# A change to a kernel

A Trainium2 kernel in raw Bass. Each change is traced through the code before it is run; then its result is given, and at the end why.

## The inputs

From the reference program:

~~~python
D_MODEL = 1024
BATCH = 1
SEQ = 256
DEPTH = 1
D_MIX = D_MODEL
GLA_HEADS = 4
GLA_HEAD_V = (D_MIX // 2) // GLA_HEADS
GLA_HEAD_K = GLA_HEAD_V // 2
GLA_GATE_RANK = 16
GLA_GATE_TAU = 16.0
GLA_CHUNK = 64
MOBA_HEADS = 4
MOBA_HEAD_DIM = (D_MIX - GLA_HEADS * GLA_HEAD_V) // MOBA_HEADS
MOBA_BLOCK = 256
MOBA_TOPK = 3
MOBA_QUERY_GROUP = 8
ROPE_THETA = 10000.0
D_FF = -(-8 * D_MODEL // (3 * 256)) * 256
EPS = 1e-6
GLA_QK = GLA_HEADS * GLA_HEAD_K
GLA_V = GLA_HEADS * GLA_HEAD_V
MOBA_W = MOBA_HEADS * MOBA_HEAD_DIM
IN_SIZES = (GLA_QK, GLA_QK, GLA_V, GLA_V, GLA_GATE_RANK, MOBA_W, MOBA_W, MOBA_W)
IN_OFFSETS = tuple(int(o) for o in np.cumsum((0,) + IN_SIZES))
D_IN_PROJ = IN_OFFSETS[-1]
kernel_name = "hymba_gla_moba_hybrid_block"
_drawn_inputs = setup_inputs
def setup_inputs(seed: int = 0) -> dict:
    key = jax.random.key(seed)
    ks = jax.random.split(key, 16)
    f32 = jnp.float32
    nrm = lambda k, shape, fan: jax.random.normal(k, shape, f32) * (fan ** -0.5)
    gain = lambda k, shape: 1.0 + 0.02 * jax.random.normal(k, shape, f32)
    x = jax.random.normal(ks[0], (BATCH, SEQ, D_MODEL), f32)
    offsets = jax.random.randint(ks[1], (BATCH, 1), 0, 1024, dtype=jnp.int32)
    positions = (offsets + jnp.arange(SEQ, dtype=jnp.int32)[None, :]).astype(jnp.int32)
    return {
        "x": x,
        "positions": positions,
        "norm1_gain": gain(ks[2], (DEPTH, D_MODEL)),
        "w_in": nrm(ks[3], (DEPTH, D_MODEL, D_IN_PROJ), D_MODEL),
        "w_gate_up": nrm(ks[4], (DEPTH, GLA_GATE_RANK, GLA_QK), GLA_GATE_RANK),
        "b_gate": 0.1 * jax.random.normal(ks[5], (DEPTH, GLA_QK), f32),
        "gla_out_gain": gain(ks[6], (DEPTH, GLA_HEAD_V)),
        "moba_out_gain": gain(ks[7], (DEPTH, MOBA_HEAD_DIM)),
        "w_out": nrm(ks[8], (DEPTH, D_MIX, D_MODEL), D_MIX),
        "norm2_gain": gain(ks[9], (DEPTH, D_MODEL)),
        "w_ffn_gate": nrm(ks[10], (DEPTH, D_MODEL, D_FF), D_MODEL),
        "w_ffn_up": nrm(ks[11], (DEPTH, D_MODEL, D_FF), D_MODEL),
        "w_ffn_down": nrm(ks[12], (DEPTH, D_FF, D_MODEL), D_FF),
        "final_norm_gain": gain(ks[13], (D_MODEL,)),
    }
def setup_inputs(seed=0):
    import zlib
    import numpy as np
    out = dict(_drawn_inputs(seed))
    spreads = {}
    factors = {'b_gate': 3.565,
     'gla_out_gain': 7.518,
     'moba_out_gain': 4.533,
     'norm2_gain': 4.757,
     'final_norm_gain': 2.75}
    for name, (base, spread) in spreads.items():
        noise = np.random.default_rng([zlib.crc32(name.encode()), seed]).standard_normal(out[name].shape)
        drawn = base * np.exp(spread * noise) if base else spread * noise
        out[name] = __import__('jax').numpy.asarray(drawn.astype(out[name].dtype))
    for name, factor in factors.items():
        out[name] = (out[name] * factor).astype(out[name].dtype)
    return out
~~~

## The kernel

This version passes the check below. Parts that the changes do not touch are left out, as marked.

~~~python
from contextlib import ExitStack
import numpy as np
import concourse.bass as bass
from concourse import mybir
P = 128
SEQ, D = 256, 1024
T = SEQ // P
KC = D // P
HEADS = 4
DV = 128
DK = 64
PAIRS = HEADS // 2
MID = P // 2
RANK = 16
TAU = 16.0
QK = HEADS * DK
W = HEADS * DV
HALF = DV // 2
D_FF = 2816
EPS = 1e-6
ROPE_THETA = 10000.0
GQK, GV, GR, LOW, MQ, MK, MV = np.cumsum([0, 2 * QK, W, W, RANK, W, W]).tolist()
BLOCKS = (GQK, MQ, MK, MV, GV, GR)
FF = 256
PHASES = D_FF // FF
UNIT = 2048
RAW, RING = 3, 6
IN_UNITS, OUT_UNITS = 2 * len(BLOCKS), 4
EARLY = 2
# ... lines 30 to 36 stand in the diff
QUADS = P // SQUARE
TURNED, MOVED = (0, 1), (2, 3)
GLA_TILES = 4 * PAIRS + PAIRS
MOBA_TILES = T * HEADS
X2T_BANKS = (3, 2)
X3_PARTS = ((0, 0, 512), (0, 512, 1024), (1, 0, 512), (1, 512, 768), (1, 768, 1024))
LAST_BANKS = (2, 0)
ROOT_D = float(D) ** -0.5
OUT1_DVE = ((0, 384), (384, 704))
OUT1_ACT = (704, 1024)
MASKED = -3.0e38
PI_BELOW = float(np.nextafter(np.float32(np.pi), np.float32(0)))
MAGIC = 1.5 * 2.0 ** 23
NORM1_ROW, NORM2_ROW, GLA_ROW, MOBA_ROW, GAIN_ROWS = 0, KC, 2 * KC, 2 * KC + 1, 2 * KC + 2
TWO_PI_BITS, TWO_PI_SCALE = 0x6487ED5110B4611A62633145C, 96
# ... lines 52 to 63 left out
def build_block(nc, x, positions, norm1_gain, w_in, w_gate_up, b_gate, gla_out_gain, moba_out_gain,
# ... lines 65 to 69 left out
    with ExitStack() as ctx:
        def sb(name, shape, dt=f32):
            return ctx.enter_context(nc.sbuf_tensor(name, [P, *shape], dt))
        def sem(name):
            return ctx.enter_context(nc.semaphore(name))
        acc = ctx.enter_context(nc.psum_tensor("acc", [P, 4, 512], f32))
        aux = ctx.enter_context(nc.psum_tensor("aux", [P, 4, 512], f32))
        raw = sb("raw", [RAW, UNIT])
        w_hi = sb("w_hi", [RING, UNIT], f32r)
        w_lo = sb("w_lo", [RING, UNIT], f32r)
        x_sb = sb("x_sb", [T, D])
        aT_hi = sb("aT_hi", [KC, SEQ], f32r)
        aT_lo = sb("aT_lo", [KC, SEQ], f32r)
        pT_hi = sb("pT_hi", [2, SEQ], f32r)
        pT_lo = sb("pT_lo", [2, SEQ], f32r)
# ... lines 85 to 94 left out
        low_raw = sb("low_raw", [KC, RANK])
        w_up = sb("w_up", [QK])
# ... lines 97 to 106 left out
        l2_h = sb("l2_h", [2 * HEADS])
        rstd_h = sb("rstd_h", [2, 2 * HEADS])
        lowT = sb("lowT", [SEQ])
        glaT = sb("glaT", [GLA_TILES, P])
        state = sb("state", [HEADS, DV])
        row_max = sb("row_max", [2 * HEADS])
        neg_max = sb("neg_max", [2 * HEADS])
        row_sum = sb("row_sum", [2 * HEADS])
        gv = sb("gv", [T, W])
        mv = sb("mv", [T, W])
        reuse_a = sb("reuse_a", [1024])
        reuse_b = sb("reuse_b", [1024])
        reuse_c = sb("reuse_c", [1536])
        reuse_d = sb("reuse_d", [1024])
        reuse_e = sb("reuse_e", [2048])
# ... lines 122 to 128 stand in the diff
        freq_row = reuse_c[0:1, 2 * P:2 * P + HALF]
        freq_col = reuse_c[0:HALF, 3 * P:3 * P + 1]
        freq = acc[:, 3, P:P + HALF]
        warm = w_lo[:, RING - 1, 0:SEQ]
        gain_rows = reuse_d[:, 0:P]
        other_rows = reuse_d[:, P:2 * P]
        gain_f = reuse_a[:, :]
        gqk = reuse_a[:, :].rearrange("p (t n) -> p t n", t=T)
        o_gla = reuse_a[:, :].rearrange("p (t h v) -> p t h v", t=T, h=HEADS)
        soft = reuse_b[:, 0:512].rearrange("p (t n) -> p t n", t=T)
        log_a = reuse_b[:, 512:1024].rearrange("p (t n) -> p t n", t=T)
        log_hi = pT_hi[:, :, :].rearrange("p k s -> p (k s)")
        log_lo = pT_lo[:, :, :].rearrange("p k s -> p (k s)")
        a_gla = reuse_b[:, :].rearrange("p (t h s) -> p t h s", t=T, h=HEADS)
        q_mid, k_mid = (reuse_c[:, 512 * i:512 * i + 512].rearrange("p (t n) -> p t n", t=T) for i in range(2))
        q_cum, k_end = (reuse_c[:, 1024 + QK * i:1024 + QK * (i + 1)] for i in range(2))
        gla_rows = reuse_c[:, 0:GLA_TILES * P].rearrange("p (n c i) -> p c n i", c=QUADS, i=SQUARE)
        gla_squares = reuse_f[:, 0:GLA_TILES * P].rearrange("p (c n i) -> p c n i", c=QUADS, i=SQUARE)
# ... lines 147 to 151 left out
        gla_headsT = reuse_b[:, :].rearrange("p (t h s) -> p t h s", t=T, h=HEADS)
        head_squares_sb = reuse_c[:, 0:1024].rearrange("p (t c h i) -> p t c h i", t=T, c=QUADS, i=SQUARE)
        m_raw = reuse_d[:, :].rearrange("p (t h d) -> p t h d", t=T, h=HEADS)
        o_moba = m_raw
        m_flat = reuse_d[:, :].rearrange("p (t n) -> p t n", t=T)
# ... lines 157 to 159 left out
        m_columns = reuse_a[:, :].rearrange("p (c n i) -> p c n i", c=QUADS, i=SQUARE)
        mT_q = reuse_f[:, 0:1024].rearrange("p (t h s) -> p t h s", t=T, h=HEADS)
        mT_k = reuse_f[:, 1024:2048].rearrange("p (h s) -> p h s", h=HEADS)
        m_rows = reuse_e[:, 0:1024].rearrange("p (n c i) -> p c n i", c=QUADS, i=SQUARE)
        m_squares = reuse_c[:, 0:1024].rearrange("p (c n i) -> p c n i", c=QUADS, i=SQUARE)
        probT = reuse_f[:, 0:1536].rearrange("p (b h q) -> p b h q", b=3, h=HEADS)
        silu_r = reuse_f[:, 0:1024].rearrange("p (t h v) -> p t h v", t=T, h=HEADS)
        x2T_left = reuse_b[:, :].rearrange("p (t k s) -> p t k s", t=T, k=4)
        x2_squares = reuse_d[:, :].rearrange("p (t c k i) -> p t c k i", t=T, c=QUADS, i=SQUARE)
# ... lines 169 to 172 left out
        low_loaded = sem("low_loaded")
# ... lines 174 to 178 left out
        up_loaded = sem("up_loaded")
# ... lines 180 to 183 left out
        pos_ready = sem("pos_ready")
        freq_in_psum = sem("freq_in_psum")
        freq_ready = sem("freq_ready")
        gain_f_loaded = sem("gain_f_loaded")
        raw_loaded = [sem(f"raw_loaded_{s}") for s in range(RAW)]
        out_stored = sem("out_stored")
        consts_built = sem("consts_built")
        ident_built = sem("ident_built")
        pool_seq = sem("pool_seq")
        act_seq = sem("act_seq")
        dve_seq = sem("dve_seq")
        gains_in_psum = sem("gains_in_psum")
        gains_ready = sem("gains_ready")
        xT_in_psum = sem("xT_in_psum")
        xT_hi_ready = sem("xT_hi_ready")
# ... lines 199 to 206 stand in the diff
        unit_used = sem("unit_used")
        ss_ready = sem("ss_ready")
        rstd_ready = sem("rstd_ready")
        rstd_h_ready = sem("rstd_h_ready")
        ms_h_ready = sem("ms_h_ready")
        angles_ready = sem("angles_ready")
        sin_ready = sem("sin_ready")
        tile0_in_psum = sem("tile0_in_psum")
        block_ready = sem("block_ready")
        rotated = sem("rotated")
        lowT_ready = sem("lowT_ready")
        logits_in_psum = sem("logits_in_psum")
        logits_ready = sem("logits_ready")
        soft_ready = sem("soft_ready")
# ... lines 221 to 282 left out
        m_moves = nc.dram_tensor("m_moves", (P, QUADS, MOBA_TILES * SQUARE), f32).ap()
        block = ctx.enter_context(nc.Block())
        @block.sync
        def _(sp):
            def load_first(n):
                sp.dma_start(raw[:, n // 4, (n % 4) * 512:(n % 4 + 1) * 512],
                             w_in[0, n * P:(n + 1) * P, BLOCKS[0]:BLOCKS[0] + 512]).then_inc(first_loaded[n], 16)
            for t in range(T):
                sp.dma_start(x_sb[:, t, :], x[0, t * P:(t + 1) * P, :]).then_inc(x_loaded[t], 16)
            for n in range(KC):
                load_first(n)
            def load_unit(slot, parts):
                for dst, src in parts:
                    sp.dma_start(dst, src).then_inc(raw_loaded[slot], 16)
            def rows_unit(slot, w, row, n_rows, col, width):
                buf = raw[:, slot, :].rearrange("p (k n) -> p k n", k=n_rows)
                half = n_rows // 2
                load_unit(slot, [(buf[:, h * half:(h + 1) * half, :],
                                  w[row + h * half * P:row + (h + 1) * half * P, col:col + width]
                                  .rearrange("(k p) n -> p k n", p=P)) for h in range(2)])
            def gate_up_unit(slot, j, h):
                buf = raw[:, slot, :].rearrange("p (k w n) -> p k w n", k=4, w=2)
                rows = slice(4 * P * h, 4 * P * (h + 1))
                load_unit(slot, [(buf[:, :, g, :], w[0, rows, bass.ds(j * FF, FF)].rearrange("(k p) n -> p k n", p=P))
                                 for g, w in enumerate((w_ffn_gate, w_ffn_up))])
            def down_unit(slot, j):
                buf = raw[:, slot, :].rearrange("p (k n) -> p k n", k=2)
                load_unit(slot, [(buf[:, k, :], w_ffn_down[0, bass.ds(j * FF + k * P, P), :]) for k in range(2)])
            def raw_free(u):
                if isinstance(u, int) and u < RAW + EARLY:
                    sp.wait_ge(first_lo_ready, 4 * (u - RAW + 1))
                else:
                    sp.wait_ge(lo_ready, u - RAW - EARLY + 1)
            sp.dma_start(low_raw[:, :, :], w_in[0, :, LOW:LOW + RANK].rearrange("(k p) n -> p k n", p=P)).then_inc(low_loaded, 16)
            for u in range(EARLY, RAW):
                rows_unit(u, w_in[0], (u % 2) * 4 * P, 4, BLOCKS[u // 2], 512)
            for row, n_rows, src in ((NORM2_ROW, KC, norm2_gain.rearrange("l (k p) -> (l k) p", p=P)),
# ... lines 320 to 327 stand in the diff
                    raw_free(u)
                    rows_unit(u % RAW, w_in[0], (u % 2) * 4 * P, 4, BLOCKS[u // 2], 512)
            def squares_out(ready, n, moves, squares, moved):
                sp.wait_ge(ready, n)
                sp.dma_start(moves, squares.rearrange("p c n i -> p c (n i)")).then_inc(moved, 16)
            def columns_back(moved, moves, columns, landed):
                sp.wait_ge(moved, 16)
                for c in range(QUADS):
                    sp.dma_start(columns[SQUARE * c:SQUARE * (c + 1)].rearrange("p g n i -> p g (n i)"),
                                 moves[:, c, :].rearrange("(g j) n -> j g n", g=QUADS)).then_inc(landed, 16)
            in_units(RAW, 11)
            squares_out(m_squares_ready, 1, m_moves, m_squares, m_moved_out)
            columns_back(m_moved_out, m_moves, m_columns, m_columns_back)
            in_units(11, IN_UNITS)
            for n in range(OUT_UNITS):
# ... lines 343 to 354 left out
            sp.wait_ge(x2_ready, 2 * T)
            sp.dma_start(gain_f, final_norm_gain.unsqueeze(0).to_broadcast([P, D])).then_inc(gain_f_loaded, 16)
            with sp.Fori(0, LOOPED) as i:
# ... lines 358 to 362 left out
            for ready, n, t, (lo, hi) in ((out0_left_ready, 1, 0, (0, 512)), (out0_right_ready, 1, 0, (512, D)),
                                          (out1_by_dve, 1, 1, OUT1_DVE[0]), (out1_by_dve, 2, 1, OUT1_DVE[1])):
                sp.wait_ge(ready, n)
                sp.dma_start(out[0, t * P:(t + 1) * P, lo:hi], out_sb[:, t, lo:hi]).then_inc(out_stored, 16)
            sp.wait_ge(out_stored, 16 * 5)
        @block.gpsimd
        def _(pool):
# ... lines 370 to 377 left out
            nc.gpsimd.memset(w_up[:, :], 0.0).then_inc(up_zeroed, 1)
# ... lines 379 to 389 left out
                nc.gpsimd.affine_select(out=dst, in_=tri, compare_op=ALU.is_ge, fill=0.0, base=0,
                                        pattern=[[1, P]], channel_multiplier=-1)
            nc.gpsimd.affine_select(out=tri_rest[:, :], in_=rest, compare_op=ALU.is_ge, fill=0.0, base=-1,
                                    pattern=[[-1, P]], channel_multiplier=1)
            diagonal = causal[:, P:2 * P]
            then(nc.gpsimd.affine_select(out=diagonal, in_=diagonal, compare_op=ALU.is_ge, fill=MASKED, base=0,
                                         pattern=[[-1, P]], channel_multiplier=1))
            nc.gpsimd.memset(tri_mid[0:MID, MID:P].bitcast(f32), 0.0)
            before_mid = tri_mid[0:MID, 0:MID].bitcast(f32)
            then(nc.gpsimd.memset(before_mid, -1.0 / TAU))
            nc.gpsimd.affine_select(out=tri_mid[0:MID, 0:MID], in_=before_mid, compare_op=ALU.is_ge, fill=0.0, base=-1,
                                    pattern=[[-1, MID]], channel_multiplier=1).then_inc(consts_built, 1)
            pool.wait_ge(consts_built, 1)
            def wide_rstd(norm, t):
                pool.wait_ge(ss_ready, norm * T + t + 1)
# ... lines 405 to 413 stand in the diff
            nc.gpsimd.memset(reuse_b[:, :], 0.0).then_inc(a_zeroed, 1)
            for group in range(2):
                pool.wait_ge(ms_h_ready, group + 1)
                nc.gpsimd.tensor_tensor(rstd_h[:, group, :], ms_h[:, group, :], minus_half[:, :],
                                        ALU.pow).then_inc(rstd_h_ready, 1)
            for t in range(T):
                wide_rstd(1, t)
            for n, (t, lo, hi) in enumerate(X3_PARTS[:3]):
                pool.wait_ge(x3_sums_ready, n + 1)
                last = nc.gpsimd.tensor_scalar(ms_f[:, n:n + 1], ss_f[:, n:n + 1], ms_f[:, n - 1:n] if lo else EPS, None, ALU.add)
                if t == 1:
                    last.then_inc(ms_first_ready, 1)
                else:
                    then(last)
                if hi == D:
# ... lines 429 to 433 left out
        def _(pe):
            def product(dst, k, t, right_hi, right_lo, first, last, left_hi=aT_hi, left_lo=aT_lo):
                tok = slice(t * P, (t + 1) * P)
# ... lines 437 to 442 left out
            def weights(slot, width, k, lo=0, hi=None):
                hi = width if hi is None else hi
                return (w_hi[:, slot, k * width + lo:k * width + hi], w_lo[:, slot, k * width + lo:k * width + hi])
            def warm_up(n):
                for _ in range(n):
                    nc.tensor.matmul(acc[:, 2, 0:SEQ], warm[:, 0:P], warm, start=True, stop=True)
# ... lines 449 to 451 left out
            def x_transposed(t, banks):
                for bank in banks:
                    for k in (2 * bank, 2 * bank + 1):
                        last = nc.tensor.transpose(aux[:, bank, (k % 2) * SEQ + t * P:(k % 2) * SEQ + (t + 1) * P],
# ... lines 456 to 461 left out
            nc.tensor.transpose(acc[:, 3, NORM1_ROW:NORM1_ROW + KC], gain_rows[0:KC, :],
                                ident[0:KC, 0:KC]).then_inc(gains_in_psum, 1)
# ... lines 464 to 470 left out
            nc.tensor.transpose(freq, freq_col.to_broadcast([HALF, P]), ident[0:HALF, 0:HALF]).then_inc(freq_in_psum, 1)
            pe.wait_ge(pos_cast, 1)
            nc.tensor.transpose(acc[:, 3, KC:KC + T], pos_rows, ident[0:T, 0:T]).then_inc(pos_in_psum, 1)
            def first_row(k):
                right_hi, right_lo = weights(k // 4, 512, k % 4)
                toks = [slice(t * P, (t + 1) * P) for t in range(T)]
                pe.wait_ge(xT_hi_ready, k + 1)
                pe.wait_ge(first_hi_ready, k) if k else pe.wait_ge(row0_hi_ready, 1)
                for t in range(T):
                    nc.tensor.matmul(acc[:, t, :], aT_hi[:, k, toks[t]], right_hi, start=k == 0, stop=False)
                pe.wait_ge(first_lo_ready, k + 1)
                for t in range(T):
                    nc.tensor.matmul(acc[:, t, :], aT_hi[:, k, toks[t]], right_lo, start=False, stop=False)
                pe.wait_ge(xT_lo_ready, k + 1)
                for t in range(T):
                    last = nc.tensor.matmul(acc[:, t, :], aT_lo[:, k, toks[t]], right_hi, start=False, stop=k == KC - 1)
                    if k == KC - 1 and t == 0:
                        last.then_inc(tile0_in_psum, 1)
                if k % 4 == 3:
                    last.then_inc(unit_used, 1)
            def other_gains():
                pe.wait_ge(gains_ready, 1)
                pe.wait_ge(rows_loaded, 48)
# ... lines 494 to 507 stand in the diff
                unit_ready(u)
                if b >= 2 and h == 0:
                    pe.wait_ge(block_ready, 2 * (b - 1))
                for t in range(T):
                    for k in range(4):
                        last = product(acc[:, 2 * (b % 2) + t, :], 4 * h + k, t, *weights(u % RING, 512, k),
                                       h == 0 and k == 0, h == 1 and k == 3)
                    if h == 1 and t == 0:
                        last.then_inc(tile0_in_psum, 1)
                    if t == 0:
                        for step in midway:
                            step()
                last.then_inc(unit_used, 1)
            def transposes(bank, blocks):
                for n, src in enumerate(blocks):
                    last = nc.tensor.transpose(aux[:, bank, n * P:(n + 1) * P], src, ident[:, :])
# ... lines 524 to 530 stand in the diff
            def cumulate():
                pe.wait_ge(log_a_ready, 1)
                pe.wait_ge(consts_built, 1)
                nc.tensor.matmul(aux[:, 2, :], tri_mid[:, :], log_hi, start=True, stop=False)
                nc.tensor.matmul(aux[:, 2, :], tri_mid[:, :], log_lo, start=False, stop=True)
                for t, tri in enumerate((tri_rest, tri_cum)):
                    cols, dst = slice(t * QK, (t + 1) * QK), slice((1 - t) * QK, (2 - t) * QK)
                    nc.tensor.matmul(aux[:, 3, dst], tri[:, :], log_hi[:, cols], start=True, stop=False)
                    last = nc.tensor.matmul(aux[:, 3, dst], tri[:, :], log_lo[:, cols], start=False, stop=True)
                last.then_inc(cum_in_psum, 1)
            def moba_k_transposed():
                pe.wait_ge(rotated, 2)
                for n, bank in enumerate((3, 0)):
                    transposes(bank, [m_rot[:, 1, t, h, :] for h in (2 * n, 2 * n + 1)
                                      for t in range(T)]).then_inc(mT_in_psum, 1)
            def gla_scores():
                pe.wait_ge(glaT_ready, 1)
                for t in range(T):
                    for pair in range(PAIRS):
                        col = (t * PAIRS + pair) * P
                        for par in range(2):
                            rows = slice(par * DK, (par + 1) * DK)
                            n = t * PAIRS + pair
# ... lines 554 to 556 left out
            def moba_scores():
# ... lines 558 to 565 left out
                for h in range(HEADS):
                    last = nc.tensor.matmul(aux[:, 2 + h // 2, (h % 2) * SEQ:(h % 2 + 1) * SEQ], mT_q[:, 1, h, :],
# ... lines 568 to 584 left out
            def gla_updates():
                pe.wait_ge(block_ready, 10)
                pe.wait_ge(gla_ops_ready, 4)
                for pair in range(PAIRS):
                    for par in range(2):
                        h, rows = 2 * pair + par, slice(par * DK, (par + 1) * DK)
                        cols = slice(h * DV, (h + 1) * DV)
# ... lines 592 to 594 left out
            def gla_outputs():
                pe.wait_ge(a_ready, 2)
                pe.wait_ge(states_ready, 2)
                for t in range(T):
                    for h in range(HEADS):
                        cols = slice(h * DV, (h + 1) * DV)
# ... lines 601 to 606 left out
            def heads_transposed(group, banks):
                for t, bank in enumerate(banks):
                    n = 2 * group + t
                    pe.wait_ge(heads_ready, n + 1)
                    o = (o_moba, o_gla)[group]
                    transposes(bank, [o[:, t, h, :] for h in range(HEADS)]).then_inc(headsT_in_psum, 1)
            def out_product(t, group, n):
                for k in range(4):
                    u = IN_UNITS + 2 * group + k // 2
                    last = product(acc[:, 2 * t + n, :], group * HEADS + k, t,
                                   *weights(u % RING, D, k % 2, 512 * n, 512 * n + 512),
                                   group == 0 and k == 0, group == 1 and k == 3)
                    if t == 1 and n == 1 and k % 2:
                        last.then_inc(unit_used, 1)
                if group == 1 and not (t == 1 and n == 1):
                    last.then_inc(mixed_in_psum, 1)
            def x2_right_transposed(t):
                pe.wait_ge(x2_ready, 2 * t + 2)
                transposes(X2T_BANKS[t], [x_sb[:, t, k * P:(k + 1) * P] for k in range(4, KC)]).then_inc(x2T_in_psum, 1)
# ... lines 626 to 637 left out
            def down_part(slot, t, lo_col, hi_col, first=False, last=False, ks=(0, 1), stop=False):
                left = (aT_hi, aT_lo) if last else (pT_hi, pT_lo)
                n = lo_col // 512
                for k in ks:
                    ins = product(acc[:, 2 * t + n, lo_col - 512 * n:hi_col - 512 * n], k, t,
                                  *weights(slot, D, k, lo_col, hi_col), first and k == 0, (last or stop) and k == 1, *left)
# ... lines 644 to 653 left out
            def gate_up_phase(u, slot, parity):
                for h in range(2):
                    unit_ready(u + h)
                    for t in range(T):
                        gate_up((slot + h) % RING, h, t, parity)
            def ffn_phase(j, u, slot, parity, first=False):
                gate_up_phase(u, slot, parity)
                unit_ready(u + 2)
                down((slot + 2) % RING, j, first=first)
# ... lines 663 to 665 left out
            for k in range(KC):
# ... lines 667 to 689 left out
            for t in range(T):
                for h in range(2):
                    unit_ready(PHASE0 + h)
                    pe.wait_ge(x2T_hi_ready, t * KC + h * 4 + 4)
                    pe.wait_ge(x2T_lo_ready, t * KC + h * 4 + 4)
                    gate_up((PHASE0 + h) % RING, h, t, 0)
# ... lines 696 to 703 left out
            before, final = (u + 2) % RING, (UNITS - 1) % RING
# ... lines 705 to 713 left out
            for t, lo, hi in X3_PARTS[:2]:
                down_part(final, t, lo, hi, last=True).then_inc(down_in_psum, 1)
            down_part(before, 1, 512, D, stop=True).then_inc(partial_in_psum, 1)
            down_part(final, *X3_PARTS[2], last=True).then_inc(down_in_psum, 1)
            for bank, (t, lo, hi) in zip(LAST_BANKS, X3_PARTS[3:]):
                for k in range(2):
                    last = product(aux[:, bank, 0:hi - lo], k, t, *weights(final, D, k, lo, hi), k == 0, k == 1, aT_hi, aT_lo)
                last.then_inc(down_in_psum, 1)
        @block.scalar
        def _(act):
# ... lines 724 to 728 left out
            act.dma_start(gain_rows[0:KC, :], norm1_gain.rearrange("l (k p) -> (l k) p", p=P)).then_inc(norm1_loaded, 16)
# ... lines 730 to 732 left out
            def split_as(slot, fills, used=None):
# ... lines 734 to 736 left out
                nc.scalar.copy(w_hi[:, slot % RING, :], raw[:, slot % RAW, :]).then_inc(hi_ready, 1)
            def split(u):
                split_as(u, fill(u), u - RING + 1 if u >= RING else None)
# ... lines 740 to 749 left out
                    nc.scalar.activation(dst[:, t], acc[:, 2 * (b % 2) + t, :], ACT.Copy,
                                         scale=rstd[:, 0, t:t + 1]).then_inc(block_ready, 1)
            def take_xT(chunks):
                for k in chunks:
                    act.wait_ge(xT_in_psum, k // 2 + 1)
                    nc.scalar.mul(aT_hi[:, k, :], aux[:, k // 2, (k % 2) * SEQ:(k % 2 + 1) * SEQ],
                                  gains[:, NORM1_ROW + k:NORM1_ROW + k + 1]).then_inc(xT_hi_ready, 1)
            def split_first(n):
                act.wait_ge(first_loaded[n], 16)
                cols = slice((n % 4) * 512, (n % 4 + 1) * 512)
                nc.scalar.copy(w_hi[:, n // 4, cols], raw[:, n // 4, cols]).then_inc(first_hi_ready, 1)
            act.wait_ge(gains_ready, 1)
            take_xT((0, 1))
            for n in range(1, KC):
# ... lines 764 to 771 stand in the diff
            split(3)
            take_block(0, gqk)
            split(4)
            act.wait_ge(logits_ready, 1)
            then(nc.scalar.activation(soft, log_a, ACT.Abs))
            then(nc.scalar.activation(soft, soft, ACT.Exp, scale=-1.0))
            nc.scalar.activation(soft, soft, ACT.Ln, bias=one[:, :]).then_inc(soft_ready, 1)
            act.wait_ge(low_in_psum, 1)
            split(5)
            nc.scalar.preload_act_table(ACT.Exp)
            split(6)
            act.wait_ge(cum_in_psum, 1)
            nc.scalar.activation(reuse_c[:, 0:512], aux[:, 2, :], ACT.Exp)
            nc.scalar.activation(reuse_c[:, 512:1024], aux[:, 2, :], ACT.Exp, scale=-1.0)
            nc.scalar.activation(reuse_c[:, 1024:1536], aux[:, 3, :], ACT.Exp).then_inc(cum_exp_ready, 1)
            act.wait_ge(angles_ready, 1)
            act.wait_ge(consts_built, 1)
            nc.scalar.activation(sin_t[:, :, :], ang.rearrange("p (t d) -> p t d", t=T), ACT.Sin)
            nc.scalar.activation(cos_t[:, :, :], sin_arg.rearrange("p (t d) -> p t d", t=T), ACT.Sin,
                                 bias=half_pi[:, :], scale=-1.0).then_inc(sin_ready, 1)
            split(7)
            nc.scalar.preload_act_table(ACT.Exp)
            take_block(1, m_flat)
            split(8)
            def move_gla(pairs):
                for g, c in pairs:
                    last = nc.scalar.copy(glaT[SQUARE * c:SQUARE * (c + 1), :, SQUARE * g:SQUARE * (g + 1)],
                                          gla_squares[SQUARE * g:SQUARE * (g + 1), c, :, :])
                return last
            moves = [(g, c) for g in range(QUADS) for c in range(QUADS)]
# ... lines 802 to 809 left out
            nc.scalar.copy(mT_k[:, 0:2, :], aux[:, 3, :].rearrange("p (h s) -> p h s", h=2)).then_inc(mT_by_act, 1)
            split(9)
            take_block(3, mv)
            act.wait_ge(m_columns_back, 16 * QUADS)
            nc.scalar.copy(mT_q.rearrange("p t h (g i) -> p (t h) g i", g=QUADS),
# ... lines 815 to 825 left out
            for b in range(2):
                act.wait_ge(probT_in_psum, b + 1)
                nc.scalar.copy(probT[:, b, :, :], aux[:, b, :].rearrange("p (h q) -> p h q", h=HEADS)).then_inc(probT_by_act, 1)
# ... lines 829 to 837 left out
            def take_headsT(group, banks):
                row = (MOBA_ROW, GLA_ROW)[group]
                base = group * HEADS
                for t, bank in enumerate(banks):
                    act.wait_ge(headsT_in_psum, 2 * group + t + 1)
                    nc.scalar.mul(aT_hi[:, base:base + HEADS, t * P:(t + 1) * P],
# ... lines 844 to 858 left out
            def move_heads(t, groups):
                act.wait_ge(heads_turned, t + 1)
                for g in groups:
                    for c in range(QUADS):
                        last = nc.scalar.copy(gla_headsT[SQUARE * c:SQUARE * (c + 1), t, :, SQUARE * g:SQUARE * (g + 1)],
                                              head_squares_sb[SQUARE * g:SQUARE * (g + 1), t, c, :, :])
                last.then_inc(heads_by_act, 1)
            def take_gla_headsT(t):
                act.wait_ge(heads_by_act, t + 1)
                nc.scalar.mul(aT_hi[:, HEADS:2 * HEADS, t * P:(t + 1) * P], gla_headsT[:, t, :, :],
# ... lines 869 to 872 left out
            move_heads(1, range(QUADS))
            take_gla_headsT(1)
            def take_x2T(t, k, src):
                nc.scalar.mul(aT_hi[:, k, t * P:(t + 1) * P], src,
# ... lines 877 to 882 left out
            def take_x2T_right(t):
                act.wait_ge(x2T_in_psum, t + 1)
                for k in range(4, KC):
                    take_x2T(t, k, aux[:, X2T_BANKS[t], (k - 4) * P:(k - 3) * P])
            def move_x2_squares(t):
                act.wait_ge(x2_squares_ready, t + 1)
                for g in MOVED:
                    for c in range(QUADS):
                        last = nc.scalar.copy(x2T_left[SQUARE * c:SQUARE * (c + 1), t, :, SQUARE * g:SQUARE * (g + 1)],
                                              x2_squares[SQUARE * g:SQUARE * (g + 1), t, c, :, :])
# ... lines 893 to 915 left out
            def take_hiddenT(dst, src):
                nc.scalar.copy(dst, src.rearrange("p (k s) -> p k s", k=2)).then_inc(hiddenT_hi_ready, 1)
            def ffn_phase(j, u, fills, slot, parity, n_units=3):
# ... lines 919 to 921 left out
                for n in range(n_units):
                    split_as(slot + 3 + n, fills + (1 if (slot + n) % RAW >= EARLY else 0), u + (n + 4 - RING))
# ... lines 924 to 932 left out
            take_hiddenT(aT_hi[:, 0:2, :], aux[:, 1, :])
            def x3_squares(n):
                t, lo, hi = X3_PARTS[n]
                act.wait_ge(x3_ready, n + 1)
                nc.scalar.activation(reuse_f[:, t * D + lo:t * D + hi], x_sb[:, t, lo:hi], ACT.Square, scale=ROOT_D,
# ... lines 938 to 947 left out
            lo, hi = OUT1_ACT
            nc.scalar.mul(out_sb[:, 1, lo:hi], out_sb[:, 1, lo:hi], rstd[:, 2, 1:2]).then_inc(out1_right_ready, 1)
            act.wait_ge(out1_right_ready, 1)
            act.dma_start(out[0, P:SEQ, lo:hi], out_sb[:, 1, lo:hi]).then_inc(out_stored, 16)
        @block.vector
        def _(dve):
# ... lines 954 to 958 left out
            def split(u, slot=None):
                slot = u if slot is None else slot
                dve.wait_ge(hi_ready, u - EARLY + 1)
                nc.vector.tensor_tensor(w_lo[:, slot % RING, :], raw[:, slot % RAW, :],
                                        w_hi[:, slot % RING, :].bitcast(f32), ALU.subtract).then_inc(lo_ready, 1)
            def lo_of_scaled(out_lo, src, gain, hi):
                return nc.vector.scalar_tensor_tensor(out=out_lo, in0=src, scalar=gain, in1=hi.bitcast(f32),
                                                      op0=ALU.mult, op1=ALU.subtract)
            def take_xT(chunks):
                for k in chunks:
                    dve.wait_ge(xT_hi_ready, k // 2 * 2 + 2)
                    lo_of_scaled(aT_lo[:, k, :], aux[:, k // 2, (k % 2) * SEQ:(k % 2 + 1) * SEQ],
                                 gains[:, NORM1_ROW + k:NORM1_ROW + k + 1], aT_hi[:, k, :]).then_inc(xT_lo_ready, 1)
            def split_first(n):
                slot, cols = n // 4, slice((n % 4) * 512, (n % 4 + 1) * 512)
                if n:
                    dve.wait_ge(first_hi_ready, n)
                else:
                    dve.wait_ge(first_loaded[0], 16)
                    nc.vector.tensor_copy(w_hi[:, 0, cols], raw[:, 0, cols]).then_inc(row0_hi_ready, 1)
                    dve.wait_ge(row0_hi_ready, 1)
                nc.vector.tensor_tensor(w_lo[:, slot, cols], raw[:, slot, cols], w_hi[:, slot, cols].bitcast(f32),
                                        ALU.subtract).then_inc(first_lo_ready, 1)
            nc.vector.memset(warm.bitcast(f32), 0.0).then_inc(warm_built, 1)
            dve.wait_ge(gains_in_psum, 1)
            nc.vector.tensor_copy(gains[:, 0:KC], acc[:, 3, 0:KC]).then_inc(gains_ready, 1)
# ... lines 985 to 991 left out
            for n in range(1, KC):
                take_xT((n,))
                split_first(n)
            def nearest_turns():
                then(nc.vector.tensor_scalar(turns, ang, 1.0 / (2.0 * np.pi), MAGIC, ALU.mult, ALU.add))
                then(nc.vector.tensor_scalar(turns, turns, -MAGIC, None, ALU.add))
            def take_off(n, part):
                then(nc.vector.scalar_tensor_tensor(out=ang, in0=n, scalar=-part, in1=ang, op0=ALU.mult, op1=ALU.add))
            dve.wait_ge(pos_in_psum, 1)
            nc.vector.tensor_copy(pos_f[:, :], acc[:, 3, KC:KC + T]).then_inc(pos_ready, 1)
# ... lines 1002 to 1008 left out
            then(nc.vector.tensor_tensor(turns_lo, turns, turns_hi.bitcast(f32), ALU.subtract))
# ... lines 1010 to 1013 left out
            dve.wait_ge(low_in_psum, 1)
            nc.vector.tensor_copy(lowT[:, :], aux[:, 2, 0:SEQ]).then_inc(lowT_ready, 1)
            dve.wait_ge(gains_in_psum, 2)
            nc.vector.tensor_copy(gains[:, KC:GAIN_ROWS], aux[:, 3, 0:GAIN_ROWS - KC]).then_inc(gains_ready, 1)
# ... lines 1018 to 1023 left out
            for t in range(T):
                last = nc.vector.scalar_tensor_tensor(out=log_a[:, t, :], in0=aux[:, 1, t * QK:(t + 1) * QK],
                                                      scalar=rstd[:, 0, t:t + 1], in1=gate_bias, op0=ALU.mult, op1=ALU.add)
# ... lines 1027 to 1032 left out
            then(nc.vector.scalar_tensor_tensor(out=log_a, in0=log_a, scalar=0.0, in1=soft, op0=ALU.min, op1=ALU.subtract))
            then(nc.vector.tensor_copy(log_hi, reuse_b[:, 512:1024]))
            nc.vector.tensor_tensor(log_lo, reuse_b[:, 512:1024], log_hi.bitcast(f32), ALU.subtract).then_inc(log_a_ready, 1)
# ... lines 1036 to 1041 left out
            def rotate(which):
                dve.wait_ge(block_ready, 4 + 2 * which)
                dve.wait_ge(sin_ready, 1)
                cos, sin = (v[:, :, :].unsqueeze(2).to_broadcast([P, T, HEADS, HALF]) for v in (cos_t, sin_t))
# ... lines 1046 to 1050 left out
                then(nc.vector.tensor_tensor(out_a, out_a, rot_tmp, ALU.subtract))
                then(nc.vector.tensor_tensor(rot_tmp, a, sin, ALU.mult))
                nc.vector.tensor_tensor(out_b, out_b, rot_tmp, ALU.add).then_inc(rotated, 1)
# ... lines 1054 to 1075 left out
            mask = gla_mask[:, :].bitcast(i32).unsqueeze(1).to_broadcast([P, PAIRS, P])
# ... lines 1077 to 1084 left out
            then(nc.vector.tensor_tensor(s_0, aux[:, 1, :].rearrange("p (h k) -> p h k", h=HEADS),
                                         causal[:, P:2 * P].unsqueeze(1).to_broadcast([P, HEADS, P]), ALU.add))
            then(nc.vector.reduce_max(row_max[:, 0:HEADS], s_0, AX.X))
            nc.vector.tensor_scalar(neg_max[:, 0:HEADS], row_max[:, 0:HEADS], -SCALE, None, ALU.mult).then_inc(max_ready, 1)
            for n in range(2):
                dve.wait_ge(scores_in_psum, n + 2)
                last = nc.vector.tensor_tensor(s_1[:, 2 * n:2 * n + 2, :], aux[:, 2 + n, :].rearrange("p (h k) -> p h k", h=2),
                                               causal[:, :].unsqueeze(1).to_broadcast([P, 2, 2 * P]), ALU.add)
# ... lines 1093 to 1103 left out
            def head_squares(group):
                dve.wait_ge(sq_ready, 2 * group + 2)
                then(nc.vector.reduce_sum(ss_h[:, group, :], squares.rearrange("p (c v) -> p c v", v=DV), AX.X))
            def normed(group, t, bank, dst):
                factor = rstd_h[:, group, t * HEADS:(t + 1) * HEADS].unsqueeze(2).to_broadcast([P, HEADS, DV])
# ... lines 1109 to 1113 left out
            nc.vector.scalar_tensor_tensor(out=ms_h[:, 0, :], in0=ss_h[:, 0, :], scalar=1.0 / DV, in1=l2_h[:, :],
                                           op0=ALU.mult, op1=ALU.add).then_inc(ms_h_ready, 1)
            dve.wait_ge(update_in_psum, 1)
            for par in range(2):
                rows = slice(par * DK, (par + 1) * DK)
# ... lines 1119 to 1126 left out
            nc.vector.tensor_scalar(ms_h[:, 1, :], ss_h[:, 1, :], 1.0 / DV, EPS, ALU.mult, ALU.add).then_inc(ms_h_ready, 1)
            def take_headsT(group, banks):
                row = (MOBA_ROW, GLA_ROW)[group]
                base = group * HEADS
                for t, bank in enumerate(banks):
                    dve.wait_ge(headsT_hi_ready, 2 * group + t + 1)
                    dst = slice(base, base + HEADS), slice(t * P, (t + 1) * P)
                    lo_of_scaled(aT_lo[:, dst[0], dst[1]], aux[:, bank, :].rearrange("p (h q) -> p h q", h=HEADS),
                                 gains[:, row:row + 1], aT_hi[:, dst[0], dst[1]]).then_inc(headsT_lo_ready, 1)
# ... lines 1136 to 1143 left out
            for t in range(T):
                dve.wait_ge(heads_ready, T + t + 1)
                nc.vector.transpose(head_squares_sb[:, t], o_gla[:, t, :, :].rearrange("p h (c i) -> p c h i", c=QUADS)
                                    ).then_inc(heads_turned, 1)
            rows = o_gla[:, 0, :, :].rearrange("p h (c i) -> p h c i", c=QUADS)
            for g in (0, 1):
                for c in range(QUADS):
                    last = nc.vector.transpose(gla_headsT[SQUARE * c:SQUARE * (c + 1), 0, :, SQUARE * g:SQUARE * (g + 1)],
                                               rows[SQUARE * g:SQUARE * (g + 1), :, c, :])
            last.then_inc(heads_by_dve, 1)
            def take_gla_headsT(t):
                dve.wait_ge(headsT_hi_ready, T + t + 1)
                dst = slice(HEADS, 2 * HEADS), slice(t * P, (t + 1) * P)
                lo_of_scaled(aT_lo[:, dst[0], dst[1]], gla_headsT[:, t, :, :], gains[:, GLA_ROW:GLA_ROW + 1],
                             aT_hi[:, dst[0], dst[1]]).then_inc(headsT_lo_ready, 1)
            take_gla_headsT(0)
            split(17)
            def residual(t, n, ready):
                cols = slice(512 * n, 512 * n + 512)
                nc.vector.tensor_tensor(x_sb[:, t, cols], acc[:, 2 * t + n, :], x_sb[:, t, cols], ALU.add).then_inc(ready, 1)
            def take_x2T(t, k, src):
                tok = slice(t * P, (t + 1) * P)
                lo_of_scaled(aT_lo[:, k, tok], src, gains[:, NORM2_ROW + k:NORM2_ROW + k + 1],
                             aT_hi[:, k, tok]).then_inc(x2T_lo_ready, 1)
            def take_x2T_left(t):
                for k in range(4):
                    dve.wait_ge(x2T_hi_ready, t * KC + k + 1)
                    take_x2T(t, k, x2T_left[:, t, k, :])
            def take_x2T_right(t):
                dve.wait_ge(x2T_hi_ready, (t + 1) * KC)
                for k in range(4, KC):
                    take_x2T(t, k, aux[:, X2T_BANKS[t], (k - 4) * P:(k - 3) * P])
            x2_rows = x_sb[:, :, 0:512].rearrange("p t (k c i) -> p t c k i", k=4, c=QUADS)
# ... lines 1177 to 1179 left out
            def turn_x2_left(t, groups):
                for g in groups:
                    for c in range(QUADS):
                        last = nc.vector.transpose(x2T_left[SQUARE * c:SQUARE * (c + 1), t, :, SQUARE * g:SQUARE * (g + 1)],
                                                   x2_rows[SQUARE * g:SQUARE * (g + 1), t, c, :, :])
# ... lines 1185 to 1212 left out
            def build_hiddenT(j):
                dve.wait_ge(hidden_ready, j * 2)
                rows = hidden.rearrange("p t (k c i) -> p t k c i", k=2, c=QUADS)
                cols = hiddenT.rearrange("p (k t g i) -> p t k g i", k=2, t=T, g=QUADS)
                for g in range(QUADS):
                    for c in range(QUADS):
                        last = nc.vector.transpose(cols[SQUARE * c:SQUARE * (c + 1), :, :, g, :],
                                                   rows[SQUARE * g:SQUARE * (g + 1), :, :, c, :])
                last.then_inc(hiddenT_built, 1)
            def take_hiddenT(j, hi, lo, src):
                dve.wait_ge(hiddenT_hi_ready, j)
                nc.vector.tensor_tensor(lo, src.rearrange("p (k s) -> p k s", k=2), hi.bitcast(f32),
                                        ALU.subtract).then_inc(hiddenT_lo_ready, 1)
# ... lines 1226 to 1237 left out
            take_hiddenT(PHASES, aT_hi[:, 0:2, :], aT_lo[:, 0:2, :], aux[:, 1, :])
            def x3_part(n):
                t, lo, hi = X3_PARTS[n]
                dve.wait_ge(down_in_psum, n + 1)
                if n < 3:
                    residual(t, lo // 512, x3_ready)
                else:
                    dve.wait_ge(partial_added, 1)
                    nc.vector.tensor_tensor(x_sb[:, t, lo:hi], aux[:, LAST_BANKS[n - 3], 0:hi - lo], x_sb[:, t, lo:hi],
                                            ALU.add).then_inc(x3_ready, 1)
            def gain_part(n):
                t, lo, hi = X3_PARTS[n]
                dve.wait_ge(x3_ready, n + 1)
                nc.vector.tensor_tensor(out_sb[:, t, lo:hi], x_sb[:, t, lo:hi], gain_f[:, lo:hi], ALU.mult).then_inc(gained, 1)
# ... lines 1252 to 1266 left out
            nc.vector.scalar_tensor_tensor(out=ms_f[:, 4:5], in0=ss_f[:, 3:4], scalar=ss_f[:, 4:5], in1=ms_f[:, 2:3],
                                           op0=ALU.add, op1=ALU.add).then_inc(ms_ready, 1)
# ... lines 1269 to 1272 left out
            for lo, hi in OUT1_DVE:
                nc.vector.tensor_scalar(out_sb[:, 1, lo:hi], out_sb[:, 1, lo:hi], rstd[:, 2, 1:2], None,
                                        ALU.mult).then_inc(out1_by_dve, 1)
_INS = ["x", "positions", "norm1_gain", "w_in", "w_gate_up", "b_gate", "gla_out_gain", "moba_out_gain", "w_out",
        "norm2_gain", "w_ffn_gate", "w_ffn_up", "w_ffn_down", "final_norm_gain"]
def kernel(**inputs):
# ... lines 1279 to 1287 left out
    out = nc.dram_tensor("out", (1, SEQ, D), _mybir.dt.float32, kind="ExternalOutput").ap()
# ... lines 1289 to 1291 left out
~~~

## The check

Each version is built for the chip and then run in the instruction-level simulator with its race detector on. The run must end, and the outputs must be finite and agree with the reference within bounds. A version can fail by a data race, a semaphore race, a deadlock, NaN or inf, wrong values, a read of memory that it has not written, or a refusal by the build. The simulator fills memory that was never written with NaN and refuses most reads of bytes that still belong to an earlier tile. The race detector takes semaphore waits and drains, with what follows from them, as order. Queue order serves between TensorE's matmuls and transposes, except in the row-tile case below; on another engine it does not order a compute instruction's write after an earlier compute instruction's read, whatever the distance. It also counts as data races, when nothing orders them, two engines on one PSUM bank and 32-partition quadrant, reads included; two matmuls from different row tiles of one tiling mode into one bank and quadrant; and two Pool instructions in which different Q7 cores both read or both write the same 16 partitions, the cores being counted from each operand's start partition. A wait on an engine's compute instruction covers its earlier compute instructions. Most reads of SBUF or PSUM bytes last written under another tensor's name are refused, padding included.

## Change 1, to the kernel above

~~~diff
--- before.py
+++ after.py
@@ -30,7 +30,7 @@
 PHASE0 = IN_UNITS + OUT_UNITS
 UNITS = PHASE0 + 3 * PHASES
 LOOPED = (PHASES - 3) // 2
-LOW_COPIES = [P, KC, P // (2 * RANK), RANK]
+LOW_COPIES = [P, KC, 2, RANK]
 SCALE = float(DV) ** -0.5
 GATE_UP_BANKS = ((0, 3), (2, 1))
 SQUARE = 32
@@ -122,7 +122,8 @@
         reuse_f = sb("reuse_f", [2048])
         gate_bias = mv[:, 0, W - QK:W]
         rot_tmp = mv[:, :, 0:HEADS * HALF].rearrange("p t (h d) -> p t h d", h=HEADS)
-        low_w = w_hi[:, RING - 1, 0:KC * P].rearrange("p (k r w n) -> p k r w n", k=KC, w=2, n=RANK)
+        low_w = reuse_d[:, 512:512 + KC * SQUARE].rearrange("p (k w n) -> p k w n", k=KC, n=RANK)
+        xT_raw = [half[:, :].rearrange("p (b n) -> p b n", b=2)[:, b, :] for half in (reuse_a, reuse_b) for b in range(2)]
         turns_hi = w_lo[:, RING - 2, 0:P]
         pos_i = reuse_c[0:T, 0:P].bitcast(i32)
         pos_rows = reuse_c[0:T, P:2 * P]
@@ -199,8 +200,8 @@
         xT_lo_ready = sem("xT_lo_ready")
         first_hi_ready = sem("first_hi_ready")
         first_lo_ready = sem("first_lo_ready")
-        low_hi_ready = sem("low_hi_ready")
-        low_lo_ready = sem("low_lo_ready")
+        low_w_ready = sem("low_w_ready")
+        xT_raw_ready = sem("xT_raw_ready")
         low_in_psum = sem("low_in_psum")
         hi_ready = sem("hi_ready")
         lo_ready = sem("lo_ready")
@@ -320,8 +321,8 @@
                                      (GLA_ROW, 1, gla_out_gain), (MOBA_ROW, 1, moba_out_gain)):
                 sp.dma_start(other_rows[row - KC:row - KC + n_rows, :], src).then_inc(rows_loaded, 16)
             sp.wait_ge(up_zeroed, 1)
-            for n in range(2):
-                sp.dma_start(w_up[n * RANK:(n + 1) * RANK, :], w_gate_up[0]).then_inc(up_loaded, 16)
+            for n in range(QUADS):
+                sp.dma_start(w_up[n * SQUARE:n * SQUARE + RANK, :], w_gate_up[0]).then_inc(up_loaded, 16)
             sp.dma_start(gate_bias, b_gate.to_broadcast([P, QK])).then_inc(bias_loaded, 16)
             def in_units(lo, hi):
                 for u in range(lo, hi):
@@ -405,9 +406,16 @@
                 then(nc.gpsimd.tensor_scalar(ms[:, norm, t:t + 1], ss[:, norm, t:t + 1], 1.0 / D, EPS, ALU.mult, ALU.add))
                 nc.gpsimd.tensor_tensor(rstd[:, norm, t:t + 1], ms[:, norm, t:t + 1], minus_half[:, 0:1],
                                         ALU.pow).then_inc(rstd_ready, 1)
-            pool.wait_ge(low_hi_ready, 1)
-            nc.gpsimd.tensor_tensor(low_w[:, :, :, 1, :], low_raw[:, :, :].unsqueeze(2).to_broadcast(LOW_COPIES),
-                                    low_w[:, :, :, 0, :].bitcast(f32), ALU.subtract).then_inc(low_lo_ready, 1)
+            def rejoin_xT(pair):
+                pool.wait_ge(xT_lo_ready, 2 * pair + 2)
+                hi, lo = (v[:, 2 * pair:2 * pair + 2, :].rearrange("p k s -> p (k s)").bitcast(f32) for v in (aT_hi, aT_lo))
+                nc.gpsimd.tensor_tensor(xT_raw[pair], hi, lo, ALU.add).then_inc(xT_raw_ready, 1)
+            for pair in range(2):
+                rejoin_xT(pair)
+            pool.wait_ge(low_loaded, 16)
+            nc.gpsimd.tensor_copy(low_w, low_raw[:, :, :].unsqueeze(2).to_broadcast(LOW_COPIES)).then_inc(low_w_ready, 1)
+            for pair in range(2, KC // 2):
+                rejoin_xT(pair)
             for t in range(T):
                 wide_rstd(0, t)
             pool.wait_ge(cum_in_psum, 1)
@@ -494,14 +502,12 @@
                 nc.tensor.transpose(aux[:, 3, 0:GAIN_ROWS - KC], other_rows[0:GAIN_ROWS - KC, :],
                                     ident[0:GAIN_ROWS - KC, 0:GAIN_ROWS - KC]).then_inc(gains_in_psum, 1)
             def gate_low():
-                pe.wait_ge(low_hi_ready, 1)
-                pe.wait_ge(low_lo_ready, 1)
-                pe.wait_ge(xT_hi_ready, KC)
-                pe.wait_ge(xT_lo_ready, KC)
+                pe.wait_ge(low_w_ready, 1)
+                pe.wait_ge(xT_raw_ready, KC // 2)
                 for k in range(KC):
-                    left = w_hi[:, RING - 1, k * P:(k + 1) * P]
-                    nc.tensor.matmul(aux[:, 2, 0:SEQ], left, aT_hi[:, k, :], start=k == 0, stop=False)
-                    last = nc.tensor.matmul(aux[:, 2, 0:SEQ], left, aT_lo[:, k, :], start=False, stop=k == KC - 1)
+                    group = slice(k % QUADS * SQUARE, (k % QUADS + 1) * SQUARE)
+                    last = nc.tensor.matmul(aux[group, 2, 0:SEQ], low_w[:, k, :, :].rearrange("p w n -> p (w n)"),
+                                            xT_raw[k // 2][:, k % 2 * SEQ:(k % 2 + 1) * SEQ], start=k < QUADS, stop=k >= QUADS)
                 last.then_inc(low_in_psum, 1)
             def in_unit(u, midway=()):
                 b, h = u // 2, u % 2
@@ -524,7 +530,7 @@
                 return last
             def logits():
                 pe.wait_ge(lowT_ready, 1)
-                pe.wait_ge(up_loaded, 32)
+                pe.wait_ge(up_loaded, 16 * QUADS)
                 for t in range(T):
                     last = nc.tensor.matmul(aux[:, 1, t * QK:(t + 1) * QK], lowT[:, t * P:(t + 1) * P], w_up[:, :], start=True, stop=True)
                 last.then_inc(logits_in_psum, 1)
@@ -764,8 +770,6 @@
                 split_first(n)
                 if n % 2:
                     take_xT((n + 1, n + 2) if n < KC - 1 else ())
-            act.wait_ge(low_loaded, 16)
-            nc.scalar.copy(low_w[:, :, :, 0, :], low_raw[:, :, :].unsqueeze(2).to_broadcast(LOW_COPIES)).then_inc(low_hi_ready, 1)
             split(2)
             for t in range(T):
                 sum_squares(0, t)
~~~

### Trace

1. The hunks in order.
   - `LOW_COPIES` becomes [128, 8, 2, 16].
   - `low_w` moves from `w_hi` slot 5 to `reuse_d[:, 512:768]`, plain f32. New `xT_raw` is four [128, 512] views of `reuse_a` and `reuse_b`.
   - Semaphores `low_hi_ready` and `low_lo_ready` go; `low_w_ready` and `xT_raw_ready` come.
   - SP loads `w_up` four times, at partitions 0, 32, 64 and 96, 16 rows each.
   - Pool replaces its subtraction by four `rejoin_xT` adds and one copy into `low_w`, all before `wide_rstd(0, t)`.
   - PE `gate_low` becomes eight fp32 matmuls into quadrants of `aux` bank 2.
   - `logits` waits for `16 * QUADS`. ACT loses its wait on `low_loaded` and its copy.

2. Shapes of `low_w`. `KC * SQUARE` = 256 columns, split as k=8, w=2, n=16. The source `low_raw` is [128, 8, 16], unsqueezed and broadcast to [128, 8, 2, 16], so the copy matches. Each `low_w[:, k, :, :]` flattens to 32 contiguous columns. Pool writes SBUF from SBUF, which is legal. `gain_rows` and `other_rows` occupy columns 0 to 255 of `reuse_d`, disjoint from 512 to 767.

3. Shapes of `xT_raw`. The list order is a[0:512], a[512:1024], b[0:512], b[512:1024]. Pair 0 takes chunks 0 and 1, pair 3 takes chunks 6 and 7. In `gate_low`, k=0 reads `xT_raw[0][:, 0:256]`, k=5 reads `xT_raw[2][:, 256:512]`, k=7 reads `xT_raw[3][:, 256:512]`. All match the chunk number.

4. Is each rejoin fed? Pair 0 waits `xT_lo_ready` 2 and pair 3 waits 8. DVE increments that once per chunk in order, and each low part itself waits on `xT_hi_ready`, so the high part is ordered too. The sum of high and low restores nearly the full fp32 value. `xT_raw_ready` reaches 4, equal to `KC // 2`.

5. Does the arithmetic still give the gate? Group g accumulates k=g and k=g+4: k=0..3 have `start=True`, k=4..7 have `start=False, stop=True`. The Trainium skill's page on PSUM says `first_mm` clears the bank only on the quadrants written, so the start at k=1 does not disturb quadrant 0. Each group leaves 16 partial rows and 16 duplicates. `w_up` is non-zero only on partitions 32g to 32g+15, so `logits` sums four partials once each, and duplicates meet zeros. Values are right.

6. PSUM conflicts in bank 2. All eight matmuls use 128 contraction rows, hence one row tile; different column tiles may share a bank. The k and k+4 pair relies on TensorE order, which serves. Old contents of bank 2 were x chunks 4 and 5, whose readers on ACT and DVE are covered by pair 2's wait for `xT_lo_ready` 6 and so by `xT_raw_ready`. DVE then copies bank 2 after `low_in_psum`.

7. `up_loaded`: four DMAs give 64 and the wait is 64. `up_zeroed` precedes the loads. Nothing dangling among printed lines: no wait on either removed semaphore remains. ACT's `low_loaded` wait has moved to Pool, which now is the only printed reader of `low_raw`.

8. Could the Pool sequence block? `low_loaded` comes from SP without a wait on Pool, and `xT_lo_ready` needs PE transposes, ACT and DVE. `wide_rstd(0, t)` comes later than before, but the rejoins need nothing that depends on `rstd`. No cycle shows.

9. Who overwrites the new buffers next? `low_w` in `reuse_d`: ACT's `take_block(1, m_flat)` comes after `act.wait_ge(low_in_psum, 1)` in ACT's program, and that wait covers all eight matmuls. The `reuse_b` half: DVE writes `log_a` after logits, which need `lowT_ready`, which needs `low_in_psum`. ACT writes `soft` after `logits_ready`. Both are closed.

10. The `reuse_a` half is different. `gqk` is the whole of `reuse_a`, and ACT runs `split(3)`, `take_block(0, gqk)`, `split(4)`, then the wait on `logits_ready`, and only later `low_in_psum`. So the write of `gqk` comes before any printed ACT wait that covers `gate_low`. What does ACT have by then? It scales by `rstd[:, 0, t:t + 1]`, so presumably it has `rstd_ready`, which follows Pool's rejoins and orders write after write. Pool waits on nothing from `gate_low`. `split(3)` and `split(2)` have `used=None` and wait only on raw fills.

11. The product being evacuated is signalled by `first_row(7)`: `tile0_in_psum` reaches 1 at t=0 and `unit_used` reaches 2 after its last matmul. `gate_low` reads `xT_raw[0]` and `xT_raw[1]` at k=0..3. If it is issued behind `first_row(7)`, neither signal covers it, and nothing orders PE's reads before ACT's write of `gqk[:, 0, :]` = `reuse_a[:, 0:512]`. Its call site and the waits inside `take_block` are in omitted lines. It needs every chunk, including the last low part, and Pool's chain after that, so a place behind the first rows, perhaps as a `midway` step of unit 2, is the natural reading. Before the change this was harmless, as `gate_low` read `w_hi` slot 5, guarded by the `low_in_psum` wait in front of `split(5)`. That guard now stands after the write that needs it.

12. Remaining places. Later overwrites of `aT_hi` by heads are downstream of `rstd_ready`, which covers Pool's reads. The Pool operands all start at partition 0, so each core keeps its own partitions. Early users of `reuse_a` or `reuse_b` among omitted views, and the dump target of `sum_squares`, cannot be seen.

13. Weighing: arithmetic, counts and PSUM rules hold. The one open hazard is a write after read on `reuse_a`, PE's `gate_low` against ACT's `take_block(0, gqk)`, with no printed semaphore between them. It escapes only if `gate_low` is issued before the end of `first_row(7)` or `take_block` waits for something further. The forecast is a data race there.

Verdict before the run: it fails with a data race (chance of passing: 33 in 100).

### Result

The version failed with a data race.

~~~text
RaceCondition: Single-core race (core 0)
WRITE(reuse_a) without proper synchronization with prior op READ(reuse_a) which is PE instruction #85, but this WRITE is only synchronized with PE instructions through #83.
Prior Instruction I-446 :  PE Matmult wait:S[xT_raw_ready]>=4 out=[dt.float32@aux_set+1024:[[2048, 32], [1, 256]]] in=[dt.float32@reuse_a_set:[[1024, 128], [1, 256]], dt.float32@reuse_d_set+512:[[1024, 128], [1, 32]]] start_tensor_calc=True stop_tensor_calc=False tile_size=(128, 32) tile_position=(0, 0) 
Current Instruction I-1436 : ACT Activation wait:S[rstd_ready]>=1 out=[dt.float32@reuse_a_set:[[1024, 128], [1, 512]]] in=[dt.float32@acc_set:[[2048, 128], [1, 512]], 0, dt.float32@rstd_set:[[6, 128], [1, 1]], 0] func=ActivationFunctionType.Copy  update:S[block_ready]++1
~~~

## Trying a fix

Steps 10 and 11 found it: PE #85 is `gate_low`'s k=0 matmul reading `xT_raw[0]` in `reuse_a`. ACT I-1436 is `take_block(0, gqk)` at t=0, ordered only through PE #83. It needs `low_in_psum` first, which covers all eight matmuls and both `reuse_a` halves.

~~~diff
--- before.py
+++ after.py
@@ -775,4 +775,5 @@
                 sum_squares(0, t)
             split(3)
+            act.wait_ge(low_in_psum, 1)
             take_block(0, gqk)
             split(4)
~~~

`low_in_psum` comes from the last `gate_low` matmul, so both writes of `gqk` follow every read of `xT_raw`. A deadlock would need `gate_low` to sit behind PE work that waits for block 0 or a later split. The numbers #83 and #85 put it likely right behind `first_row(7)`, and its Pool inputs need nothing later from ACT. The overwrites of `reuse_b` and `reuse_d` are already ordered. Left-out lines may still hide another race, a smaller risk. Chance of passing: 86 in 100.

The patched version passed the check.

The run confirms that the added wait on `low_in_psum` clears the race and brings no deadlock; the patched version was not run on a chip. It cures the fault and keeps the whole change. ACT gives up copying out block 0 while `gate_low` still runs. The later wait before `split(5)` is now redundant and could go. The forecast's place for `gate_low`, right behind `first_row(7)`, is a guess at left-out lines; the pass fits it without showing it.

## Why change 1 failed

The rule is from the Trainium skill's architecture page: engines run in parallel, and unsynchronised access to the same memory is a real hazard. `rstd_ready` orders Pool's writes of `reuse_a` before ACT's, but says nothing of PE's reads. Before the change ACT's later wait was enough, because `gate_low` read nothing in `reuse_a`.

A chip could overwrite x before PE reads it; not run.

The trace in hindsight. The forecast was right, by the true cause. Steps 10 and 11 decided it, and both hold in what the verdict needs: the `gqk` write stands before ACT's `low_in_psum` wait, and the signals that ACT has by then do not cover `gate_low`.

Both steps rested on left-out lines: the waits inside `take_block` and the call site of `gate_low`. The message settles them as far as needed, since it shows the Copy waiting on `rstd_ready` and the read outside what ACT has synchronised with. Step 11's guess that `gate_low` is a `midway` step of unit 2 is likely wrong: one PE instruction lies between the covered one and the read, while the t=0 products of unit 2 would put at least four matmuls there. More likely it directly follows `first_row(7)`; the call site itself is not printed. The trace named no second fault, and none showed.

To carry over. When an operand moves to a buffer that is reused later, find the later writes of the new buffer and check that each is ordered after the reader's completion; a wait placed to guard the old buffer may come after that write.
